# A change to a kernel

A Trainium2 kernel in raw Bass. Each change is traced through the code before it is run; then its result is given, and at the end why.

## The inputs

From the reference program:

~~~python
D_MODEL = 1024
BATCH = 1
SEQ = 256
DEPTH = 2
DEC_BATCH = 8
DEC_SEQ = 1
PAST_LEN = 1024
PAGE_SIZE = 128
N_A_LAYERS = DEPTH // 2
N_B_LAYERS = DEPTH - N_A_LAYERS
D_PLE = 256
D_FF = 2816
EPS = 1e-6
SSM_EXPAND = 2
D_INNER = SSM_EXPAND * D_MODEL
SSM_HEAD_DIM = 64
SSM_HEADS = D_INNER // SSM_HEAD_DIM
SSM_GROUPS = 8
HEADS_PER_GROUP = SSM_HEADS // SSM_GROUPS
D_STATE = 128
CONV_W = 4
CONV_DIM = D_INNER + 2 * SSM_GROUPS * D_STATE
SSD_CHUNK = 128
ATT_HEAD_DIM = 64
ATT_HEADS = D_MODEL // ATT_HEAD_DIM
ATT_KV_HEADS = 4
ATT_GROUP = ATT_HEADS // ATT_KV_HEADS
WINDOW = 128
Q_BLOCK = 128
ROPE_THETA = 10000.0
kernel_name = "yoco_mamba2_swa_sink_macaron_decoder_step"
F32 = jnp.float32
~~~

The reference program's inputs, by name, type and shape:

~~~text
x_prompt: float32 [1, 256, 1024]
x_sample: float32 [8, 1, 1024]
state_ssm: float32 [1, 8, 32, 64, 128]
state_conv: float32 [1, 8, 3, 4096]
cache_k: float32 [8, 128, 4, 64]
cache_v: float32 [8, 128, 4, 64]
p_prompt: float32 [2, 1, 256, 256]
p_sample: float32 [2, 8, 1, 256]
ffn1_norm: float32 [2, 1024]
ffn1_wi: float32 [2, 1024, 5632]
ffn1_wo: float32 [2, 2816, 1024]
mix_norm: float32 [2, 1024]
ffn2_norm: float32 [2, 1024]
ffn2_wi: float32 [2, 1024, 5632]
ffn2_wo: float32 [2, 2816, 1024]
ple_norm: float32 [2, 1024]
ple_gate: float32 [2, 1024, 1024]
ple_proj: float32 [2, 256, 1024]
ssm_in: float32 [1, 1024, 6176]
ssm_conv_w: float32 [1, 4, 4096]
ssm_conv_b: float32 [1, 4096]
ssm_dt_bias: float32 [1, 32]
ssm_a_log: float32 [1, 32]
ssm_d: float32 [1, 32]
ssm_norm: float32 [1, 2048]
ssm_out: float32 [1, 2048, 1024]
kv_norm: float32 [1024]
w_kv: float32 [1024, 512]
k_norm: float32 [64]
w_q: float32 [1, 1024, 1024]
q_norm: float32 [1, 64]
attn_sinks: float32 [1, 16]
w_o: float32 [1, 1024, 1024]
~~~

## The kernel

This version passes the check below. Parts that the changes do not touch are left out, as marked.

~~~python
from contextlib import ExitStack
import numpy as np
import concourse.bass as bass
from concourse import mybir
F32 = mybir.dt.float32
F32R = mybir.dt.float32r
ACT = mybir.ActivationFunctionType
ALU = mybir.AluOpType
AX = mybir.AxisListType
P = 128
D = 1024
KT = D // P
T = 256
SEQS = 8
N = T + SEQS
FT = 2816 // P
EPS = 1e-6
HEADS = 32
XT = 16
G = 8
# ... lines 21 to 43 left out
C_ID, C_TRI, C_ONE, C_BLK, C_ROT, C_COS, C_SIN, C_MASK = 0, 128, 256, 384, 512, 640, 640 + N, 640 + 2 * N
# ... lines 45 to 49 left out
V_CW, V_CB, V_D, V_NG, V_ALOG, V_DTB, V_KN, V_QN, V_SINKD, V_SINK = 72, 200, 232, 248, 264, 265, 266, 267, 268, 269
# ... lines 51 to 65 left out
GATE_AT = [19, 22, 26, 30, 36, 46, 48, 50]
NORM_AT = [t_ + 1 for t_ in GATE_AT]
ROOT_AT = [NORM_AT[3], NORM_AT[7]]
APPLY_AT = 43
SLOTS = ROOT_AT[1] + 1
SPREAD_AT = [7, 8]
H0_BUF = [0, 1, 2, 0, 1, 2, 1, 1]
H0_FIRST = {9: 1, 13: 2}
H0_NEXT = {0: 3, 1: 4, 2: 5, 4: 6, 6: 7}
def sin_bank(j):
    return j if j < 4 else j + 1 if j < 7 else (j + 1) % 2
def h0_turn(g):
    return H0_BUF[:g + 1].count(H0_BUF[g])
def late_unit(n):
    if n < 17:
        return U0["f2i0"] + 10 + 2 * n
    if n < 40:
        return U0["pp0"] + n - 17
    return U0["f1i1"] + 4 + 5 * (n - 40) // 3
PAIRS = 8
QUERY_BANK = [0, 1, 3, 1, 0, 1, 0, 1]
EMBED_BANK = [0, 1, 2, 4, 5, 2, 4, 5]
FIRST_EMBED_BANK = [4, 5, 6, 7] + [(A0["pp0"] + _m) % 4 for _m in range(4)]
def unit(base, i, j):
    return base + j + 4 * i, (base + j) // RING + i, (base + j) % RING
def trunk_kernel(nc, weights, xT, pT, cst, vec, convst, ssm0, kcT, vc_in, ck, cv,
                 y_out, ssm_p, conv_t, kv_p, ssm_s, conv_h, k_old, v_old, kv_new):
    dtx_rows = nc.dram_tensor("dtx_rows", (G, SEQS * 256), F32, kind="Internal").ap()
    stat_rows = nc.dram_tensor("stat_rows", (G, N), F32, kind="Internal").ap()
    with ExitStack() as ctx:
        def sb(name, shape, dt=F32):
            return ctx.enter_context(nc.sbuf_tensor(name, shape, dt))
        def sem(name):
            return ctx.enter_context(nc.semaphore(name))
        raw = sb("raw", [P, RING, UNIT])
        whi = sb("whi", [P, RING, UNIT], F32R)
        wlo = sb("wlo", [P, RING, UNIT], F32R)
        x = sb("x", [P, KT, N])
        xh = sb("xh", [P, KT, N], F32R)
        xl = sb("xl", [P, KT, N], F32R)
        sq = sb("sq", [P, KT * N])
        with nc.sbuf_tensor("under", [P, 2 * FT * N], F32) as under:
            h0buf = [under[:, o:o + 2048] for o in (0, 8 * N, 22 * N)]
# ... lines 109 to 115 stand in the diff
        hh = sb("hh", [P, FT, N], F32R)
        hl = sb("hl", [P, FT, N], F32R)
        xact = sb("xact", [P, CT, N])
        with nc.sbuf_tensor("xh2", [P, KT, N], F32R) as xh2, nc.sbuf_tensor("xl2", [P, KT, N], F32R) as xl2:
            pass
        zs = sb("zs", [P, XT, N])
        ph = sb("ph", [P, 2, N], F32R)
        pl = sb("pl", [P, 2, N], F32R)
        gu = sb("gu", [P, 4, N])
        rstd = sb("rstd", [P, N])
        cs = sb("cs", [P, NC_])
        vs = sb("vs", [P, NV])
        avec = sb("avec", [P, 1])
        gsq = sb("gsq", [P, 2, N])
        small = sb("small", [P, 1024])
        bank = [ctx.enter_context(nc.psum_tensor(f"bank{b}", [P, 512], F32)) for b in range(4)]
        scores_ = ctx.enter_context(nc.psum_tensor("bank45", [P, 2, 512], F32))
        bank += [scores_[:, 0, :], scores_[:, 1, :]]
        turned = ctx.enter_context(nc.psum_tensor("bank67", [P, 2, 512], F32))
        bank += [turned[:, 0, :], turned[:, 1, :]]
        ident, tri, ones = cs[:, C_ID:C_ID + P], cs[:, C_TRI:C_TRI + P], cs[:, C_ONE:C_ONE + P]
        eps = cs[:, C_EPS:C_EPS + 1]
        blk, rot = cs[:, C_BLK:C_BLK + P], cs[:, C_ROT:C_ROT + P]
        cosT, sinT, mask = cs[:, C_COS:C_COS + N], cs[:, C_SIN:C_SIN + N], cs[:, C_MASK:C_MASK + 384]
        sq3 = sq[:, :].rearrange("p (k n) -> p k n", k=KT)
        raw_landed = [sem(f"raw_landed{s}") for s in range(RING)]
        hi_ready = sem("hi_ready")
        lo_ready = sem("lo_ready")
        unit_used = sem("unit_used")
        a_free = sem("a_free")
        b_done = sem("b_done")
        b_free = sem("b_free")
        xh_ready = sem("xh_ready")
        xl_ready = sem("xl_ready")
        sq_ready = sem("sq_ready")
        sq_pair = sem("sq_pair")
        sums_done = sem("sums_done")
        std_ready = sem("std_ready")
        silu_done = sem("silu_done")
        h_ready = sem("h_ready")
        hh_ready = sem("hh_ready")
        hl_ready = sem("hl_ready")
        w_init = sem("w_init")
        x_half = [sem(f"x_half{h}") for h in range(2)]
        init = sem("init")
        p_landed = sem("p_landed")
        ph_ready = sem("ph_ready")
        pl_ready = sem("pl_ready")
        pj_done = sem("pj_done")
        sig_done = sem("sig_done")
        dve_step = sem("dve_step")
        pool_step = sem("pool_step")
        stored = sem("stored")
        x_final = sem("x_final")
        conv_first = sem("conv_first")
        conv_sum = sem("conv_sum")
        conv_act = sem("conv_act")
        dt_d_step = sem("dt_d_step")
# ... lines 174 to 179 stand in the diff
        pre_const = sem("pre_const")
        hist_ready = sem("hist_ready")
        tail_copied = sem("tail_copied")
        dec_prod = sem("dec_prod")
        dec_copied = sem("dec_copied")
        dec_sel = sem("dec_sel")
        dec_read = sem("dec_read")
        dec_y = sem("dec_y")
        dtx_tr = sem("dtx_tr")
        dtx_row = sem("dtx_row")
        dtx_out = sem("dtx_out")
        h0_landed = [sem(f"h0_landed{b}") for b in range(3)]
        h0_used = sem("h0_used")
        ssd_in = sem("ssd_in")
        ssd_diff = sem("ssd_diff")
        ssd_sel = sem("ssd_sel")
        ssd_read = sem("ssd_read")
        ssd_exp = sem("ssd_exp")
        ssd_mm = sem("ssd_mm")
        ssd_part = sem("ssd_part")
        ssd_carry = sem("ssd_carry")
        ssd_isc = sem("ssd_isc")
        ssd_tr = sem("ssd_tr")
        ssd_y = sem("ssd_y")
        tok_ready = sem("tok_ready")
        z_silu = sem("z_silu")
        gated = sem("gated")
        gated_sq = sem("gated_sq")
        gated_pair = sem("gated_pair")
        gated_sum = sem("gated_sum")
        gated_std = sem("gated_std")
        stat_ready = sem("stat_ready")
        stat_out = sem("stat_out")
        stat_in = sem("stat_in")
        gn_ready = sem("gn_ready")
        st_out = [sem("st_out0"), sem("st_out1")]
        conv_out = sem("conv_out")
        late_a_in = [sem("late_a_in0"), sem("late_a_in1")]
        late_b_in = [sem("late_b_in0"), sem("late_b_in1")]
        late_scaled = sem("late_scaled")
        late_outer = sem("late_outer")
        late_sum = sem("late_sum")
        late_out = [sem("late_out0"), sem("late_out1")]
        kvh_ready = sem("kvh_ready")
# ... lines 224 to 274 left out
        dact = sb("dact", [P, G, 4, SEQS])
# ... lines 276 to 319 left out
        def link(eng, step, count, ins):
            count[0] += 1
            ins.then_inc(step, 1)
            eng.wait_ge(step, count[0])
# ... lines 324 to 345 left out
        def _(pe):
# ... lines 347 to 426 left out
            def key_turn():
# ... lines 428 to 431 left out
                for c in range(2):
                    for n_ in range(2):
                        mm = pe.transpose(bank[5][:, 256 * c + 128 * n_:256 * c + 128 * n_ + 128], vf[:, n_, 128 * c:128 * c + 128], ident)
# ... lines 435 to 461 left out
            def transposes(t):
# ... lines 463 to 465 left out
                for b in range(2):
                    for n_ in range(3):
                        mm = pe.transpose(bank[6 + b][:, 128 * n_:128 * n_ + 128], probs[t % 2][:, b, 128 * n_:128 * n_ + 128], ident)
# ... lines 469 to 485 left out
            def decode_scores(kp):
# ... lines 487 to 491 left out
                for q in range(SEQS):
                    for b in range(2):
                        hs = slice(64 * b, 64 * b + 64)
                        c_ = 8 * q + 4 * kp
                        mm = pe.matmul(bank[b][:, c_:c_ + 4], kc[hs, kp, q, :], qf[hs, 4 * kp:4 * kp + 4, T + q], start=True, stop=True)
# ... lines 497 to 505 left out
            def decode_own():
                pe.wait_ge(dec_d, 2)
                pe.transpose(bank[0][:, 128:256], sTd, ident)
                pe.matmul(bank[0][0:64, 256:257], prod[0:64, 0:64], ones[0:64, 0:1], start=True, stop=True)
                pe.matmul(bank[1][64:128, 256:257], prod[64:128, 0:64], ones[64:128, 0:1], start=True, stop=True).then_inc(dec_p, 1)
            def decode_turn():
                pe.wait_ge(dec_d, 3)
                pe.transpose(bank[0][:, 128:256], dP[:, 0:128], ident)
                pe.matmul(bank[1][:, 128:256], ones, dgP, start=True, stop=True).then_inc(dec_p, 1)
            def decode_values():
                pe.wait_ge(dec_d, 4)
                for q in range(SEQS):
                    for kp in range(2):
                        for b in range(2):
                            c_ = 8 * q + 4 * kp
                            mm = pe.matmul(bank[0][64 * b:64 * b + 64, c_:c_ + 4], vc[:, q, 64 * (2 * kp + b):64 * (2 * kp + b) + 64],
                                           pTd[:, 64 * b + c_:64 * b + c_ + 4], start=True, stop=True)
# ... lines 523 to 607 left out
            def chunk_in(k):
                g, c = k // 2, k % 2
                r = slice(128 * c, 128 * c + 128)
                if c == 0:
                    pe.wait_ge(conv_act, 4 * g + 4)
                if k > 0:
                    pe.wait_ge(ssd_read, k)
                pe.matmul(bank[4][:, 0:128], xact[:, 16 + g, r], xact[:, 24 + g, r], start=True, stop=True)
                pe.transpose(bank[4][:, 128:256], xact[:, 16 + g, r], ident)
                pe.transpose(bank[4][:, 256:384], xact[:, 2 * g, r], ident)
                pe.transpose(bank[4][:, 384:512], xact[:, 2 * g + 1, r], ident).then_inc(ssd_in, 1)
                pe.wait_ge(ssd_sel, k + 1)
                if k > 1:
                    pe.wait_ge(ssd_exp, k - 1)
                if c == 1:
                    pe.wait_ge(dec_copied, [d_ < CHUNK_AT[g] + 1 for d_ in DEC_AT].count(True))
                if k == 0:
                    pe.wait_ge(pre_const, 1)
                diff = bank[5 + 2 * c][:, 0:512]
                pe.matmul(diff, diffLg[k % 2], diffR[c], start=True, stop=False)
                pe.matmul(diff, ident_r, mask_r.unsqueeze(1).to_broadcast([P, 4, P]), start=False, stop=True).then_inc(ssd_diff, 1)
            def chunk_out(k):
                g, c = k // 2, k % 2
                yb = bank[6]
                pe.wait_ge(ssd_mm, k + 1)
                if k == 0:
                    pe.wait_ge(pre_a, 3)
                if g >= 1 and c == 0:
                    pe.wait_ge(ssd_y, g)
                for h in range(4):
                    pe.matmul(yb[64 * (h % 2):64 * (h % 2) + 64, 256 * (h // 2) + 128 * c:256 * (h // 2) + 128 * c + 128],
                              xdt[k % 2][:, 64 * h:64 * h + 64], Dm[k % 2][:, 128 * h:128 * h + 128],
                              start=h < 2, stop=c == 0, skip_group_check=True)
                if k > 0:
                    pe.wait_ge(ssd_carry, k)
                mm = pe.matmul(bank[3][:, 0:256], cbb[k % 2][:, 128:256], xte[k % 2], start=True, stop=True)
                if c == 1:
                    mm = pe.matmul(bank[3][:, 256:512], xact[:, 24 + g, 128:256], h1, start=True, stop=True)
                mm.then_inc(ssd_part, 1)
            def add_inter(g):
                pe.wait_ge(ssd_isc, g + 1)
                for n_ in range(2):
                    mm = pe.matmul(bank[6][:, 256 * n_ + 128:256 * n_ + 256], isc[:, 128 * n_:128 * n_ + 128], ident,
                                   start=False, stop=True, skip_group_check=True)
# ... lines 652 to 664 stand in the diff
                pe.wait_ge(dec_prod, g + 1)
                if g > 0:
                    pe.wait_ge(dec_read, g)
# ... lines 668 to 677 stand in the diff
                    pe.wait_ge(gated_pair, g + 1)
                else:
                    pe.wait_ge(gated_sq, G)
                pe.wait_ge(dec_read, [d_ + 1 < NORM_AT[g] for d_ in DEC_AT].count(True))
                if g >= 4:
                    pe.wait_ge(gated_std, 1)
                rows = bank[2][32 * (g % 4):32 * (g % 4) + 32, 0:N]
                tiles = 1 if g < G - 1 else 2
                for k in range(tiles):
                    mm = pe.matmul(rows, ones[:, 0:32], gsq[:, k, :], start=k == 0, stop=k == tiles - 1)
                mm.then_inc(gated_sum, 1)
            def sin_unit(j):
                u, _, s = unit(U0["sin"], 0, j)
                out = bank[sin_bank(j)]
                pe.wait_ge(lo_ready, u + 1)
                if j < 7:
                    pe.wait_ge(b_free, sin_bank(j) + 1)
                else:
                    pe.wait_ge(a_free, A0["sin"] + (j - 2 if j < 9 else j + 3))
                for k in range(KT):
                    mm = split_products(out[:, 0:N], s, k, xh[:, k, :], xl[:, k, :], k == 0, k == KT - 1)
                mm.then_inc(unit_used, 1)
            def pre_tokens():
                pe.wait_ge(dt_a_step, 3)
                pe.transpose(bank[4][:, 0:64], dd[:, 0:128], ident[0:64, 0:64])
                pe.transpose(bank[4][:, 64:128], dd[:, 128:256], ident[0:64, 0:64]).then_inc(pre_p, 1)
            def pre_sums():
                pe.wait_ge(pre_d, 1)
                for c in range(2):
                    dta = da4[c][:, 0:HEADS]
                    pe.matmul(bank[5][:, 64 * c:64 * c + 32], tri, dta, start=True, stop=True)
                    pe.matmul(bank[5][:, 64 * c + 32:64 * c + 64], ones, dta, start=True, stop=True)
                    mm = pe.matmul(bank[2][:, 128 * c:128 * c + 128], da4[c], tri, start=True, stop=True)
                mm.then_inc(pre_p, 1)
                pe.wait_ge(pre_d, 2)
                pe.matmul(bank[7][:, 0:256], ones[32:64, :], dgl[32:64], start=True, stop=True)
                pe.matmul(bank[6][:, 0:256], ones[0:32, :], dgl[0:32], start=True, stop=True).then_inc(pre_p, 1)
            def dtx_rows_out():
                pe.wait_ge(b_free, 8 * 1 + 6)
                pe.wait_ge(dec_prod, G)
                pe.transpose(bank[5][:, 0:P], dtx_d[:, :, :, :].rearrange("p g s t -> p (g s t)"), ident).then_inc(dtx_tr, 1)
            ffn_in("f1i0", None)
            stage_b("f1o0", FT, "sin")
            for s_ in range(len(SIN)):
# ... lines 722 to 820 left out
        def _(act):
            steps = [0]
            def round_unit(u, q, s):
                act.wait_ge(raw_landed[s], q * 16 + 16)
                act.wait_ge(unit_used, u + 1)
                act.activation(whi[:, s, :], raw[:, s, :], ACT.Copy).then_inc(hi_ready, 1)
# ... lines 827 to 829 left out
            def late_outers(u):
                for n in range(8 * SEQS):
                    q, k = n // 8, n % 8
                    if k < 4 and late_unit(n) == u:
                        if k == 0:
                            act.wait_ge(late_b_in[q % 2], 16 * (q // 2 + 1))
                        for i in (2 * k, 2 * k + 1):
                            part = late_b(q)[:, 256 * i:256 * i + 256]
                            act.activation(part, part, ACT.Copy, scale=dact[:, q, 0, i:i + 1]).then_inc(late_outer, 1)
# ... lines 839 to 851 left out
            def high_x(m, gain, xh=xh):
                act.activation(xh[:, m, :], x[:, m, :], ACT.Copy, scale=vs[:, gain + m:gain + m + 1]).then_inc(xh_ready, 1)
# ... lines 854 to 869 left out
            def ffn_in(stage, out, ffn, aside=None, late_work=False, spread=None):
# ... lines 871 to 873 left out
                def round_h(i, p):
                    act.wait_ge(h_ready, FT * ffn + 2 * i + p + 1)
                    dst = hh[:, 2 * i + p, :] if isinstance(i, int) else hh[:, bass.ds(2 * i + p, 1), :].rearrange("p a n -> p (a n)")
                    act.activation(dst, gu[:, 2 * p + 1, :], ACT.Copy).then_inc(hh_ready, 1)
# ... lines 878 to 936 left out
            def split_p(layer):
                act.wait_ge(p_landed, 16 * (layer + 1))
                act.activation(ph[:, :, :], gsq[:, :, :], ACT.Copy).then_inc(ph_ready, 1)
# ... lines 940 to 942 left out
                if m % 4 == 0:
                    act.wait_ge(x_half[m // 4], 16)
                high_x(m, G_F1)
            for u in range(1, RING):
                round_unit(*unit(0, 0, u))
                for m in range(3 * u - 3, min(3 * u, KT)):
                    square_x(m)
            ffn_in("f1i0", "f1o0", 0)
            ahead_all("f1o0", FT)
            split_x(G_MIX, 0, "f1o0", FT)
            root("sin")
            ahead("sin", 0, 0)
            act.activation(avec[:, :], vs[:, V_ALOG:V_ALOG + 1], ACT.Exp).then_inc(dt_a_step, 1)
            act.wait_ge(dt_d_step, 2)
            act.activation(xact[:, 9, 0:66], xact[:, 9, 0:66], ACT.Exp).then_inc(dt_a_step, 1)
            act.preload_act_table(ACT.Silu)
            def tap_last(s_, c):
                act.wait_ge(a_free, A0["sin"] + s_ + 1 + 4)
                act.activation(xact[:, CONV_TILE[c], 0:T], xraw[:, c % 4, 3:3 + T], ACT.Identity,
                               scale=vs[:, V_CW + 3 * CT + c:V_CW + 3 * CT + c + 1], bias=vs[:, V_CB + c:V_CB + c + 1]).then_inc(conv_first, 1)
            def conv_silu(c):
                act.wait_ge(conv_sum, 3 * c + 3)
                act.activation(xact[:, CONV_TILE[c], 0:T], xact[:, CONV_TILE[c], 0:T], ACT.Silu).then_inc(conv_act, 1)
            def zsilu(s_, t):
                act.wait_ge(a_free, A0["sin"] + s_ + 1 + 4)
                act.activation(zs[:, t, :], zs[:, t, :], ACT.Silu).then_inc(z_silu, 1)
            def dec_silu(g):
                act.wait_ge(dec_sum, g + 1)
                act.activation(dact[:, g], dsum[g % 2], ACT.Silu).then_inc(dec_act, 1)
            def select(k):
                g, c = k // 2, k % 2
                if k == 1:
                    act.wait_ge(pre_d, 5)
                if k >= 2:
                    act.wait_ge(ssd_diff, k - 1)
                act.activation(diffLg[k % 2], diffL[c].bitcast(F32), ACT.Copy, scale=cs[:, C_SEL + g:C_SEL + g + 1]).then_inc(ssd_sel, 1)
            def decay_exp(k):
                if k + 1 < 2 * G:
                    select(k + 1)
                act.wait_ge(ssd_diff, k + 1)
                if k >= 2:
                    act.wait_ge(ssd_part, k - 1)
                act.activation(Dm[k % 2], bank[5 + 2 * (k % 2)][:, 0:512], ACT.Exp).then_inc(ssd_exp, 1)
            def copy_rows(g):
# ... lines 987 to 993 stand in the diff
            def gather_steps():
                act.wait_ge(dt_d_step, DT_STEPS)
                for q in range(4):
                    r, c = slice(32 * q, 32 * q + 32), slice(66 * q, 66 * q + 66)
                    act.activation(dd[0:32, c], xact[r, 8, 0:66], ACT.Copy)
                    ins = act.activation(dd[32:64, c], xact[r, 14, 0:66], ACT.Copy)
                ins.then_inc(dt_a_step, 1)
            for s_ in range(SLOTS):
                kind, i = SIN[s_] if s_ < len(SIN) else ("", 0)
                last, li = SIN[s_ - 1] if 0 < s_ <= len(SIN) else ("", 0)
                if 0 < s_ < len(SIN) and s_ != 5:
                    ahead("sin", 0, s_)
                if s_ == 4:
                    ahead("sin", 0, 5)
                if kind == "conv":
                    tap_last(s_, i)
                if s_ == 4:
                    gather_steps()
                if s_ == CHUNK_AT[0]:
                    decay_exp(1)
                    conv_silu(SIN[s_ - 2][1])
                if s_ - 1 in CHUNK_AT[1:]:
                    decay_exp(2 * CHUNK_AT.index(s_ - 1) + 1)
                if last == "conv" and s_ != CHUNK_AT[0] - 1:
                    conv_silu(li)
                if last == "z":
                    zsilu(s_ - 1, li)
                if s_ in DEC_SILU_AT:
                    dec_silu(DEC_SILU_AT.index(s_))
                if s_ in DEC_AT:
                    copy_rows(DEC_AT.index(s_))
                if s_ == PRE_AT + 3:
                    act.wait_ge(pre_p, 2)
                    act.activation(cum4, bank[2][:, 0:256], ACT.Copy).then_inc(pre_a, 1)
                if s_ == PRE_AT + 5:
                    act.wait_ge(pre_d, 4)
                    act.wait_ge(pre_const, 1)
                    select(0)
                    act.activation(tok[:, :, :, :], tok[:, :, :, :], ACT.Exp).then_inc(pre_a, 1)
                    act.wait_ge(pre_p, 3)
                    act.activation(da_bc[:, :, :], bank[6][:, 0:256], ACT.Exp)
                    for b in range(2):
                        hs = slice(64 * b, 64 * b + 64)
                        spread = lambda ps: ps[hs, 0:256].rearrange("p (s k b) -> p b k s", s=SEQS, b=2)[:, b]
                        act.activation(da_d[hs, :, :], spread(bank[6]), ACT.Exp)
                        ins = act.activation(dt_d[hs, :, :], spread(bank[7]), ACT.Copy)
                    ins.then_inc(pre_a, 1)
# ... lines 1041 to 1055 left out
                if 0 <= s_ - APPLY_AT < 8:
                    if s_ == APPLY_AT:
                        act.wait_ge(h0_used, 4)
                    high_z(s_ - APPLY_AT)
            act.wait_ge(h0_used, G)
# ... lines 1061 to 1068 left out
            def dtx_copy():
                act.wait_ge(dtx_tr, 1)
                act.activation(dtxt, bank[5][:, 0:P], ACT.Copy).then_inc(dtx_row, 1)
# ... lines 1072 to 1078 left out
            def kv_high(m):
                act.activation(xh[:, m, :], x[:, m, :], ACT.Copy, scale=vs[:, G_KV + m:G_KV + m + 1]).then_inc(kvh_ready, 1)
# ... lines 1081 to 1092 left out
            def embed_copy(n):
# ... lines 1094 to 1100 left out
                act.activation(pj[1][n], bank[EMBED_BANK[n]][:, 0:N], ACT.Copy).then_inc(a_free, 1)
# ... lines 1102 to 1114 left out
            def copy_turned(t):
                act.wait_ge(p_tr, t + 1)
                act.activation(probs_t[t % 2][:, :, :], turned[:, :, 0:384], ACT.Copy).then_inc(p_read, 1)
            def high_o(t):
                act.wait_ge(pv_done, t + 1)
                act.activation(hh[:, t, 0:T], bank[3][:, 0:T], ACT.Copy).then_inc(hh_ready, 1)
# ... lines 1121 to 1129 left out
            act.activation(vtok, bank[5][:, :].rearrange("p (c n) -> p c n", c=2), ACT.Copy).then_inc(v_tok, 1)
            act.activation(ident_r, ident, ACT.Copy)
            act.activation(mask_all, mask, ACT.Copy).then_inc(mask_ready, 1)
# ... lines 1133 to 1167 left out
            act.activation(hh[:, 0:KT, T:N], o32, ACT.Copy).then_inc(dec_o, 1)
# ... lines 1169 to 1178 left out
        def _(dve):
            steps = [0]
# ... lines 1181 to 1212 left out
            def row_factor(stage):
                dve.wait_ge(std_ready, NORM[stage] + 1)
                link(dve, dve_step, steps, dve.reciprocal(rstd[:, :], rstd[:, :]))
# ... lines 1216 to 1286 left out
            def gates(gate, layer, gain):
                def gated_add(j):
                    t_ = gu[:, j % 4, :]
                    dve.wait_ge(sig_done, KT * layer + j + 1)
                    link(dve, dve_step, steps, dve.tensor_tensor(t_, t_, pj[layer][j], ALU.mult))
# ... lines 1292 to 1311 left out
            def key_norm():
                dve.wait_ge(k_std, 1)
                link(dve, dve_step, steps, dve.reciprocal(gu[:, 2:4, :], gu[:, 2:4, :]))
# ... lines 1315 to 1317 left out
            def key_rope():
                dve.wait_ge(k_rot, 1)
                dve.tensor_tensor(gu[:, 2, :], bank[6][:, 0:N], sinT, ALU.mult)
                link(dve, dve_step, steps, dve.tensor_tensor(gu[:, 3, :], bank[7][:, 0:N], sinT, ALU.mult))
# ... lines 1322 to 1351 left out
            def dt_step(ins):
                link(dve, dt_d_step, n_dt, ins)
            def dt_take():
                dve.wait_ge(unit_used, U0["sin"] + 1 + RING)
                for q in range(4):
                    r, c = slice(32 * q, 32 * q + 32), slice(66 * q, 66 * q + 66)
                    ins = dve.tensor_tensor(t_[r], bank[0][r, c], rstd[r, c], ALU.mult)
                ins.then_inc(a_free, 1)
# ... lines 1360 to 1373 left out
            def dt_end():
                dt_step(dve.scalar_tensor_tensor(out=a_, in0=a_, scalar=1.0, in1=q_, op0=ALU.add, op1=ALU.mult))
                dt_step(dve.scalar_tensor_tensor(out=a_, in0=a_, scalar=2.0, in1=m_, op0=ALU.mult, op1=ALU.add))
                link(dve, dve_step, steps, dve.tensor_scalar(avec[:, :], avec[:, :], -1.0, None, ALU.mult))
# ... lines 1378 to 1396 left out
            def pre_tokens():
                dve.wait_ge(pre_p, 1)
                for c in range(2):
                    dve.tensor_copy(dtT[c], bank[4][:, 64 * c + 32:64 * c + 64])
                    ins = dve.tensor_copy(da4[c].rearrange("p (k h) -> p k h", k=4), bank[4][:, 64 * c:64 * c + 32].unsqueeze(1).to_broadcast([P, 4, HEADS]))
                ins.then_inc(pre_d, 1)
                for k in (0, 32):
                    ins = dve.tensor_tensor(dgl[k:k + 32], ident[k:k + 32, k:k + 32].unsqueeze(1).to_broadcast([32, SEQS, HEADS]),
                                            dd[k:k + 32, T:N].unsqueeze(2).to_broadcast([32, SEQS, HEADS]), ALU.mult)
                ins.then_inc(pre_d, 1)
            def pre_sums():
# ... lines 1408 to 1410 left out
                link(dve, dve_step, steps, dve.tensor_copy(tok[:, :, 2, :], cum_ps[:, :, 1, :]))
                dve.tensor_tensor(tok[:, :, 1, :], tok[:, :, 2, :], tok[:, :, 0, :], ALU.subtract).then_inc(pre_d, 1)
                dve.wait_ge(pre_a, 1)
                for k in (32, 96):
                    ins = dve.tensor_tensor(cum4[k:k + 32], bank[2][k:k + 32, 0:256], cum4[k:k + 32].bitcast(F32), ALU.subtract)
                link(dve, dve_step, steps, ins)
            def pre_diff(c):
                R = diffR[c].rearrange("p (k l) -> p k l", k=4)
                ind = lambda n0, n1: cs[n0:n1, C_IND:C_IND + 4].unsqueeze(2).to_broadcast([n1 - n0, 4, P])
                cum_ = cum4[:, P * c:P * c + P].bitcast(F32)
                dve.tensor_tensor(R[0:64], cum_[0:64].unsqueeze(1).to_broadcast([64, 4, P]), ind(0, 64), ALU.mult)
                ins = dve.tensor_scalar(diffL[c][64:128], cum_[64:128], -1.0, None, ALU.mult)
                ins.then_inc(pre_d, 1)
# ... lines 1424 to 1426 left out
            def decode_read(g):
# ... lines 1428 to 1432 left out
                c_ = N + 24 * g
                dve.tensor_tensor(w1[g % 2], bank[2][:, c_ + 16:c_ + 24].unsqueeze(1).to_broadcast([P, 2, SEQS]),
                                  dtx_d[:, g].rearrange("p s t -> p t s"), ALU.mult)
                dve.tensor_tensor(w2[g % 2], bank[2][:, c_:c_ + 16].rearrange("p (k s) -> p k s", k=2), da_d[:, 2 * g:2 * g + 2, :], ALU.mult).then_inc(dec_read, 1)
            def by_head(a):
                return a.rearrange("p (h w) -> p h w", h=4)
            def heads(a):
                return a.unsqueeze(2).to_broadcast([P, 4, 64])
# ... lines 1441 to 1450 left out
            def carry(k):
# ... lines 1452 to 1459 left out
                link(dve, dve_step, steps, dve.tensor_tensor(by_head(h1), by_head(h1), heads(tok[:, 1, 2, 4 * g:4 * g + 4]), ALU.mult))
# ... lines 1461 to 1463 left out
            def decay(k):
                dve.wait_ge(ssd_exp, k + 1)
                dve.wait_ge(ssd_read, k + 1)
                dve.tensor_tensor(by_head(Dm[k % 2]), by_head(Dm[k % 2]), cbb[k % 2][:, 0:128].unsqueeze(1).to_broadcast([P, 4, P]), ALU.mult).then_inc(ssd_mm, 1)
            def finish(g):
                dve.wait_ge(ssd_tr, g + 1)
                for n_ in range(2):
                    xt_ = xact[:, 2 * g + n_, 0:T]
                    ins = dve.scalar_tensor_tensor(out=xt_, in0=xt_, scalar=vs[:, V_D + 2 * g + n_:V_D + 2 * g + n_ + 1],
                                                   in1=bank[6][:, 256 * n_:256 * n_ + 256], op0=ALU.mult, op1=ALU.add)
                ins.then_inc(ssd_y, 1)
# ... lines 1475 to 1488 left out
            for s_ in range(SLOTS):
# ... lines 1490 to 1541 left out
                if 0 <= s_ - APPLY_AT < 8:
                    if s_ == APPLY_AT:
                        dve.wait_ge(stat_in, 16)
                        dve.wait_ge(h0_used, 6)
# ... lines 1546 to 1572 left out
            def decode_step(n_):
                dve.wait_ge(dec_p, n_)
                if n_ == 1:
                    dve.tensor_copy(sTd[:, 0:64], bank[0][:, 0:64])
                    dve.tensor_copy(sTd[:, 64:128], bank[1][:, 0:64]).then_inc(dec_d, 1)
                    dve.tensor_tensor(prod.rearrange("p (a b) -> p a b", a=2)[:, 0, :].rearrange("p (s k i) -> p s k i", s=SEQS, k=2),
                                      qf[:, :, T:N].rearrange("p (k i) s -> p s k i", k=2),
                                      kf[:, :, T:N].rearrange("p k s -> p s k").unsqueeze(3).to_broadcast([P, SEQS, 2, 4]), ALU.mult).then_inc(dec_d, 1)
                elif n_ == 2:
# ... lines 1582 to 1584 left out
                    link(dve, dve_step, steps, dve.tensor_scalar(dS[64:128, 128:129], bank[1][64:128, 256:257], row_r[64:128], None, ALU.mult))
                    link(dve, dve_step, steps, dve.tensor_reduce(dm[:, 0:1], dS, AX.X, ALU.max))
                    link(dve, dve_step, steps, dve.tensor_scalar(dm[:, 0:1], dm[:, 0:1], vs[:, V_SINKD:V_SINKD + 1], None, ALU.max))
# ... lines 1588 to 1590 left out
                else:
                    for b in range(2):
                        hs = slice(64 * b, 64 * b + 64)
                        od3 = od[hs, :].rearrange("p (s k i) -> p s k i", s=SEQS, k=2)
                        link(dve, dve_step, steps, dve.tensor_tensor(od3, bank[1][hs, 128 + 64 * b:192 + 64 * b].rearrange("p (s k i) -> p s k i", s=SEQS, k=2),
                                                                     vf[hs, :, T:N].rearrange("p k s -> p s k").unsqueeze(3).to_broadcast([64, SEQS, 2, 4]), ALU.mult))
                        ins = dve.tensor_tensor(o32[hs].rearrange("p (k i) s -> p s k i", k=2), od3,
                                                bank[0][hs, 0:64].rearrange("p (s k i) -> p s k i", s=SEQS, k=2), ALU.add)
                    ins.then_inc(dec_d, 1)
            def decode_prob():
                dve.wait_ge(dec_a, 1)
                link(dve, dve_step, steps, dve.tensor_tensor(dm[:, 4:5], dm[:, 2:3], dm[:, 3:4], ALU.add))
                link(dve, dve_step, steps, dve.reciprocal(dm[:, 4:5], dm[:, 4:5]))
                link(dve, dve_step, steps, dve.tensor_scalar(dP, dP, dm[:, 4:5], None, ALU.mult))
                dve.tensor_scalar(dgP, ident, dP[:, 128:129], None, ALU.mult).then_inc(dec_d, 1)
            def maxima(t):
# ... lines 1607 to 1609 left out
                link(dve, dve_step, steps, dve.tensor_reduce(mx[p][:, 2:4], scores_[:, :, 128:384], AX.X, ALU.max))
                dve.wait_ge(r_ready, t + 1)
                link(dve, dve_step, steps, dve.scalar_tensor_tensor(out=mx[p], in0=mx[p], scalar=-1.0, in1=r4[:, 4 * t:4 * t + 4], op0=ALU.mult, op1=ALU.mult))
# ... lines 1613 to 1615 left out
            def probabilities(t):
                p = t % 2
                dve.wait_ge(s_exp, t + 1)
                link(dve, dve_step, steps, dve.tensor_tensor(rr[p], rs[p], es[p], ALU.add))
                link(dve, dve_step, steps, dve.reciprocal(rr[p], rr[p]))
                dve.tensor_tensor(probs[p][:, :, 0:128], probs[p][:, :, 0:128], rr[p][:, 0:2].unsqueeze(2).to_broadcast([P, 2, 128]), ALU.mult)
                dve.tensor_tensor(probs[p][:, :, 128:384], probs[p][:, :, 128:384], rr[p][:, 2:4].unsqueeze(2).to_broadcast([P, 2, 256]), ALU.mult).then_inc(s_prob, 1)
# ... lines 1623 to 1625 left out
            dve.tensor_scalar(nsink.rearrange("p (t c b) -> p t c b", t=PAIRS, c=2),
                              vs[:, V_SINK:V_SINK + AH].rearrange("p (t b) -> p t b", t=PAIRS).unsqueeze(2).to_broadcast([P, PAIRS, 2, 2]), -1.0, None, ALU.mult)
# ... lines 1628 to 1666 left out
            probabilities(7)
            decode_prob()
            low_o(6)
            ahead("q", 0, 7)
            decode_step(3)
            ahead("pp1", 0, 0)
            decode_step(4)
            low_o(7)
            dve.wait_ge(dec_o, 1)
            dve.tensor_tensor(hl[:, 0:KT, T:N], o32, hh[:, 0:KT, T:N].bitcast(F32), ALU.subtract).then_inc(dec_l, 1)
            ahead("pp1", 0, 1)
            ahead_all("o", 8)
            add_b("o", 8, 1.0, G_F2 + 8, "f2i1")
            ffn_in("f2i1", "f2o1", 3)
            ahead_all("f2o1", FT)
            add_b("f2o1", FT, 0.5, G_PLE + 8, "pg1")
            gates("pg1", 1, None)
        @block.gpsimd
        def _(pool):
            steps = [0]
            def add_squares(stage):
                n = 7 * POOLED.index(stage)
                first = 8 * NORM[stage]
                for m in range(1, KT):
                    pool.wait_ge(sq_ready, first + m + 1)
                    if m > 1:
                        pool.wait_ge(sq_pair, n + m - 1)
                    pool.tensor_tensor(sq3[:, 0, :], sq3[:, 0, :], sq3[:, m, :], ALU.add).then_inc(sq_pair, 1)
            pool.wait_ge(unit_used, 6 + RING)
            pool.dma_start(k_old, ck).then_inc(old_out, 16)
            pool.wait_ge(unit_used, 14 + RING)
            pool.dma_start(v_old, cv).then_inc(old_out, 16)
            pool.wait_ge(init, 32)
            pool.dma_start(conv_h, convs[:, :, 1:3, :]).then_inc(conv_out, 16)
            add_squares("sin")
            pool.wait_ge(sums_done, 2)
            pool.dma_start(h0buf[0], ssm0[0]).then_inc(h0_landed[0], 16)
            taps = lambda k, g0, g1: vs[:, V_CW + CT * k + 4 * g0:V_CW + CT * k + 4 * g1].unsqueeze(2).to_broadcast([P, 4 * (g1 - g0), SEQS])
            link(pool, pool_step, steps, pool.tensor_tensor(hist, convs[:, :, 0, :], taps(0, 0, G), ALU.mult))
            link(pool, pool_step, steps, pool.tensor_tensor(hist, hist, vs[:, V_CB:V_CB + CT].unsqueeze(2).to_broadcast([P, CT, SEQS]), ALU.add))
            for k in (1, 2):
                link(pool, pool_step, steps, pool.tensor_tensor(hwork, convs[:, :, k, :], taps(k, 0, G), ALU.mult))
                ins = pool.tensor_tensor(hist, hist, hwork, ALU.add)
                if k == 1:
# ... lines 1711 to 1716 stand in the diff
                link(pool, pool_step, steps, pool.tensor_copy(diffR[c][64:128].rearrange("p (k l) -> p k l", k=4),
                                                              cs[64:128, C_IND:C_IND + 4].unsqueeze(2).to_broadcast([64, 4, P])))
                ins = pool.tensor_copy(diffL[c][0:64], ones[0:64])
                link(pool, pool_step, steps, ins) if c == 0 else ins.then_inc(pre_const, 1)
            pool.wait_ge(pre_const, 1)
            def tail_copy(s_, c):
                pool.wait_ge(a_free, A0["sin"] + s_ + 1 + 4)
                pool.tensor_copy(tailraw[:, c, :], xraw[:, c % 4, T:T + 3 + SEQS]).then_inc(tail_copied, 1)
            def dec_conv(g):
                pool.wait_ge(tail_copied, 4 * g + 4)
                if g >= 2:
                    pool.wait_ge(dec_act, g - 1)
                link(pool, pool_step, steps, pool.tensor_tensor(dsum[g % 2], tailraw[:, 4 * g:4 * g + 4, 3:3 + SEQS], taps(3, g, g + 1), ALU.mult))
# ... lines 1730 to 1735 stand in the diff
                pool.tensor_tensor(t1d[:, tiles, :], dact[:, g, 2:4, :], vs[:, V_D + 2 * g:V_D + 2 * g + 2].unsqueeze(2).to_broadcast([P, 2, SEQS]), ALU.mult)
                pool.tensor_tensor(dtx_d[:, g].rearrange("p s t -> p t s"), dact[:, g, 2:4, :], dt_d[:, tiles, :], ALU.mult)
                pool.tensor_tensor(bc_d[:, g, :], dact[:, g, 0, :], dact[:, g, 1, :], ALU.mult).then_inc(dec_prod, 1)
            def dec_outputs(g):
                tiles = slice(2 * g, 2 * g + 2)
                pool.wait_ge(dec_read, g + 1)
                link(pool, pool_step, steps, pool.tensor_tensor(t1d[:, tiles, :], t1d[:, tiles, :], w1[g % 2], ALU.add))
                pool.tensor_tensor(xact[:, tiles, T:N], t1d[:, tiles, :], w2[g % 2], ALU.add).then_inc(dec_y, 1)
            def pair_squares(g):
                pool.wait_ge(gated_sq, g + 1)
                pool.tensor_tensor(gsq[:, 0, :], gsq[:, 0, :], gsq[:, 1, :], ALU.add).then_inc(gated_pair, 1)
            def stats_out(b):
                pool.wait_ge(stat_ready, b + 1)
                pool.dma_start(stat_rows[4 * b:4 * b + 4, :], st[0:P:32, :]).then_inc(stat_out, 16)
            def stats_in(b):
                pool.wait_ge(stat_out, 16 * (b + 1))
                pool.dma_start(xact[:, 8 * b:8 * b + 8:2, :], stat_rows[4 * b:4 * b + 4, :].unsqueeze(0).to_broadcast([P, 4, N])).then_inc(stat_in, 16)
            for s_ in range(SLOTS):
                if s_ in NORM_AT[:G - 1]:
                    pair_squares(NORM_AT.index(s_))
                if s_ < len(SIN) and SIN[s_][0] == "conv":
                    tail_copy(s_, SIN[s_][1])
                if s_ in H0_FIRST:
                    n = H0_FIRST[s_]
                    pool.dma_start(h0buf[n], ssm0[n]).then_inc(h0_landed[n], 16)
                if s_ - 1 in DEC_AT:
                    g = DEC_AT.index(s_ - 1)
                    if g in H0_NEXT:
                        n = H0_NEXT[g]
                        pool.wait_ge(h0_used, g + 1)
                        pool.dma_start(h0buf[H0_BUF[n]], ssm0[n]).then_inc(h0_landed[H0_BUF[n]], 16)
                if s_ - 2 in DEC_AT:
                    dec_outputs(DEC_AT.index(s_ - 2))
                if s_ in DEC_CONV_AT:
                    dec_conv(DEC_CONV_AT.index(s_))
                if s_ in DEC_PROD_AT:
                    dec_products(DEC_PROD_AT.index(s_))
                for g in range(G):
                    if s_ == CHUNK_AT[g] + 4:
                        pool.wait_ge(ssd_carry, 2 * g + 2)
                        pool.dma_start(ssm_p[:, 256 * g:256 * g + 256], state[:, g % 2, :]).then_inc(st_out[g % 2], 16)
                if s_ == ROOT_AT[0] + 2:
                    stats_out(0)
                if s_ == ROOT_AT[0] + 3:
# ... lines 1780 to 1788 left out
            def late_load(q):
# ... lines 1790 to 1795 left out
                pool.dma_start(late_b(q), dtx_rows[q:q + 1, :].to_broadcast([P, SEQS * 256])).then_inc(late_b_in[q % 2], 16)
            def late_piece(n):
# ... lines 1798 to 1801 left out
                if k < 4:
                    if k == 0:
                        pool.wait_ge(late_a_in[q % 2], 16 * (q // 2 + 1))
                    pool.tensor_tensor(by_head(part), by_head(part), da_bc[:, 2 * k:2 * k + 2, 4 * q:4 * q + 4].unsqueeze(3).to_broadcast([P, 2, 4, 64]),
# ... lines 1806 to 1827 left out
            link(pool, pool_step, steps, pool.memset(minus_half, -0.5))
# ... lines 1829 to 1843 left out
            def inverse_root(r, m, u, n, done):
                link(pool, pool_step, steps, pool.tensor_tensor(r, m, minus_half[:, 0:n], ALU.pow))
                link(pool, pool_step, steps, pool.tensor_tensor(u, r, r, ALU.mult))
                link(pool, pool_step, steps, pool.tensor_tensor(u, u, m, ALU.mult))
                link(pool, pool_step, steps, pool.tensor_scalar(u, u, -0.5, 1.5, ALU.mult, ALU.add))
# ... lines 1849 to 1907 left out
def kernel(**inputs):
# ... lines 1909 to 1948 left out
    ins = {k: nc.dram_tensor(k, v_.shape, mybir.dt.from_np(v_.dtype), kind="ExternalInput").ap() for k, v_ in arrays.items()}
# ... lines 1950 to 1952 left out
    i = ins
# ... lines 1954 to 1969 left out
~~~

## The check

Each version is built for the chip and then run in the instruction-level simulator with its race detector on. The run must end, and the outputs must be finite and agree with the reference within bounds. A version can fail by a data race, a semaphore race, a deadlock, NaN or inf, wrong values, a read of memory that it has not written, or a refusal by the build. The simulator fills memory that was never written with NaN and refuses most reads of bytes that still belong to an earlier tile.

## Change 1, to the kernel above

~~~diff
--- before.py
+++ after.py
@@ -109,7 +109,8 @@
             xraw = under[:, 16 * N:16 * N + 4 * 268].rearrange("p (k n) -> p k n", k=4)
             cbb = [under[:, 16 * N + 1072 + 256 * b:16 * N + 1328 + 256 * b] for b in range(2)]
             isc = under[:, 40 * N:40 * N + 256]
-            crow = under[:, 40 * N + 256:40 * N + 768]
+            crow = under[:, 40 * N + 256:40 * N + 512]
+            c_pad = [under[:, 40 * N + 512 + 256 * b:40 * N + 768 + 256 * b] for b in range(2)]
             late_b5 = under[:, 36 * N:36 * N + 2048]
             probs = [under[:, 8 * N + 768 * b:8 * N + 768 * b + 768].rearrange("p (b n) -> p b n", b=2) for b in range(2)]
             probs_t = [under[:, 8 * N + 1536 + 768 * b:8 * N + 2304 + 768 * b].rearrange("p (b n) -> p b n", b=2) for b in range(2)]
@@ -174,6 +175,7 @@
         dt_a_step = sem("dt_a_step")
         dec_sum = sem("dec_sum")
         dec_act = sem("dec_act")
+        dec_pad = sem("dec_pad")
         pre_p = sem("pre_p")
         pre_d = sem("pre_d")
         pre_a = sem("pre_a")
@@ -652,13 +654,13 @@
                 mm.then_inc(ssd_tr, 1)
             def decode_rows(g):
                 pe.wait_ge(h0_landed[H0_BUF[g]], 16 * h0_turn(g))
-                pe.wait_ge(dec_act, g + 1)
+                pe.wait_ge(dec_pad, g + 1)
                 pe.wait_ge(ssd_exp, 2 * [c_ + 1 < DEC_AT[g] for c_ in CHUNK_AT].count(True))
                 if g > 0:
                     pe.wait_ge(dec_copied, g)
                 for q in range(SEQS):
-                    mm = pe.matmul(bank[7][32 * (q % 4):32 * (q % 4) + 32, 256 * (q // 4):256 * (q // 4) + 256],
-                                   dact[:, g, 1, q:q + 1].to_broadcast([P, 32]), h0buf[H0_BUF[g]][:, 256 * q:256 * q + 256], start=True, stop=True)
+                    mm = pe.matmul(bank[7][32 * (q % 4):32 * (q % 4) + 32, 0:256], c_pad[g % 2][:, 32 * q:32 * q + 32],
+                                   h0buf[H0_BUF[g]][:, 256 * q:256 * q + 256], start=q < 4, stop=q >= 4)
                 mm.then_inc(h0_used, 1)
             def decode_columns(g):
                 pe.wait_ge(dec_copied, g + 1)
@@ -668,10 +670,9 @@
                 if DEC_AT[g] + 1 > NORM_AT[3]:
                     pe.wait_ge(gated_std, 1)
                 c_ = N + 24 * g
-                for i in range(2):
-                    for t in range(2):
-                        pe.matmul(bank[2][:, c_ + 8 * t + 4 * i:c_ + 8 * t + 4 * i + 4], crow[:, 256 * i + 128 * t:256 * i + 128 * t + 128],
-                                  ident[:, 0:P:32], start=True, stop=True)
+                for t in range(2):
+                    pe.matmul(bank[2][:, c_ + 8 * t:c_ + 8 * t + 8], crow[:, 128 * t:128 * t + 128],
+                              ident.rearrange("p (j w) -> p w j", w=32)[:, 0:2, :], start=True, stop=True)
                 pe.matmul(bank[2][:, c_ + 16:c_ + 24], ones, bc_d[:, g, :], start=True, stop=True).then_inc(dec_sel, 1)
             def norm_sums(g):
                 if g < G - 1:
@@ -987,7 +988,7 @@
                 act.wait_ge(h0_used, g + 1)
                 if g > 0:
                     act.wait_ge(dec_sel, g)
-                act.activation(crow, bank[7][:, 0:512], ACT.Copy).then_inc(dec_copied, 1)
+                act.activation(crow, bank[7][:, 0:256], ACT.Copy).then_inc(dec_copied, 1)
             def high_z(t):
                 act.wait_ge(gn_ready, t + 1)
                 act.activation(hh[:, t, :], zs[:, t, :], ACT.Copy).then_inc(hh_ready, 1)
@@ -1711,6 +1712,8 @@
                     link(pool, pool_step, steps, ins)
             ins.then_inc(hist_ready, 1)
             pool.wait_ge(hist_ready, 1)
+            for b in range(2):
+                link(pool, pool_step, steps, pool.memset(c_pad[b], 0.0))
             pool.tensor_copy(ident_r, ident)
             link(pool, pool_step, steps, pool.tensor_scalar(mask_r, tri, -1.0, 1e30, ALU.add, ALU.mult))
             for c in range(2):
@@ -1730,6 +1733,11 @@
                 pool.tensor_tensor(dsum[g % 2], dsum[g % 2], hist[:, 4 * g:4 * g + 4, :], ALU.add).then_inc(dec_sum, 1)
             def dec_products(g):
                 pool.wait_ge(dec_act, g + 1)
+                if g >= 2:
+                    pool.wait_ge(h0_used, g - 1)
+                for i in range(2):
+                    ins = pool.tensor_copy(c_pad[g % 2][:, 129 * i:129 * i + 97:32], dact[:, g, 1, 4 * i:4 * i + 4])
+                ins.then_inc(dec_pad, 1)
                 if g == 0:
                     pool.wait_ge(pre_a, 3)
                 tiles = slice(2 * g, 2 * g + 2)
~~~

### Trace

1. The diff, hunk by hunk.
- `under`: `crow` shrinks to 256 columns; `c_pad`, two blocks of 256, is new.
- New semaphore `dec_pad`.
- `decode_rows`: the wait on `dec_act` becomes one on `dec_pad`; the stationary operand is a slice of `c_pad`; the output is `bank[7]` columns 0:256 only, with pairs of matmuls accumulating.
- `decode_columns`: four selections of 4 columns become two of 8 in `bank[2]`.
- `copy_rows`: reads 256 columns of `bank[7]`.
- Pool prologue: two linked memsets of `c_pad`.
- `dec_products`: a wait on `h0_used`, two copies into `c_pad`, an increment of `dec_pad`.

2. Placement. N = 264, so `under` has 2·22·264 = 11616 columns. `isc` is 10560–10816, `crow` 10816–11072, `c_pad[0]` 11072–11328, `c_pad[1]` 11328–11584. All lie inside `under`. SBUF does not grow.

3. Who else owns 11072–11584? `under` is released and `hh`, `hl` follow with the same total, so the columns fall in `hl`, offsets 5264–5776, tiles 19 to 21. Stage `f1o0` reads those tiles. Does the memset wait for that? The pool passes `pool.wait_ge(sums_done, 2)` first, the same wait that lets `h0buf[0]` overwrite `hh`. The second sums belong to stage `sin`, need the finished output of `f1o0`, and follow its matmuls on PE; the Trainium skill's TensorE page says matmuls end in program order. The memset is ordered.

4. Does the mixer's own output reach them? `high_z` writes `hh[:, t, :]`, and its low half goes to `hl` for at most 16 tiles, ending at 5808 + 4224 = 10032. That is below `isc`. Closed.

5. `late_b5` spans 9504–11552 and overlaps `c_pad`. Its DMA source is `dtx_rows`, derived from `dtx_rows_out`, whose transpose waits for `dec_prod` at G. The pool's last `c_pad` write stands before that increment. Are the PE reads finished too? The final rows precede `copy_rows(7)` and `decode_columns(7)`, and the older `crow` overlap needed the later of these events to be over. The waits in `late_load` are left out, but the load cannot hold valid rows before the PE transpose in the `dtx_rows` chain. The place of the call in PE order is also unprinted; a later position than the last decode rows is what its `dec_prod` wait indicates.

6. Contents of `c_pad`. For i = 0 the slice is 0:97:32, columns 0, 32, 64, 96, from `dact[:, g, 1, 0:4]`. For i = 1 it is 129:226:32, columns 129, 161, 193, 225, from entries 4:8. In blocks of 32 these are column 0 of q = 0..3 and column 1 of q = 4..7. Everything else is zero from the memset, and later trips rewrite the same positions, so the zeros stay. Four elements on each side; shapes agree.

7. `decode_rows`. q = 0 writes quadrant 0, columns 0:256, with start. Row 0 holds the product for q = 0, rows 1–31 hold zero. q = 1..3 start quadrants 1..3. Does the start for q = 1 clear q = 0's bits? The Trainium skill's PSUM page gives the zero region as bank times the quadrants written, and calls groups in different quadrants independent. q = 4 then adds to quadrant 0: row 0 gets zero added, row 1 gets q = 4's product. q = 7 does the same in quadrant 3. Every q + 4 names the same partitions and columns as the group that q opened, and closes it. A builder check that tracked groups by whole bank would object to the four open groups; no printed line shows such a rule.

8. Operands: `c_pad` and `h0buf` are both F32, K = 128, M = 32, 256 output columns, output partitions 0/32/64/96 as before. Legal.

9. `copy_rows` reads 128 partitions × 256 columns, all written by the eight matmuls. `crow` is 256 columns. No unwritten element is read.

10. `decode_columns`. `ident.rearrange("p (j w) -> p w j", w=32)[:, 0:2, :]` names columns 32j + w in order (w, j). Output column 4w + j selects crow row 32j + w. For w = 0 that is q = j; for w = 1 it is q = 4 + j. Thus the eight columns are q = 0..7, and block 8t holds half t. `decode_read` reads `c_:c_ + 16` as (k, s), unchanged in meaning. A three-dimensional moving operand against a flat output has the same element count, 8; `mask_r.unsqueeze(1).to_broadcast` shows the same form accepted. The columns stay within 264 + 24·7 + 24 = 456 < 512.

11. Reuse of `c_pad[g % 2]`. At g = 2 the pool waits for `h0_used` ≥ 1, which is `decode_rows(0)`. At g = 7 it waits for 6, which is `decode_rows(5)`. The right buffer each time. For g = 0 and 1 the memsets precede, each completed through `link`.

12. The increment sits only on the second copy. Can the first still be writing? Each Q7 core finishes its share of one instruction before the next, and completion needs all eight cores, so the second's completion covers the first. Both copies stay on their own partitions.

13. Was ordering lost with the `dec_act` wait? The pool waits for `dec_act` ≥ g + 1 before incrementing `dec_pad`, so the old order holds through the pool. That includes ACT's earlier reads of `bank[7]`, to the extent `dec_act` ordered them. The `ssd_exp` and `dec_copied` waits remain.

14. Deadlock. `decode_rows(g)` now needs the pool to reach `dec_products(g)`. The pool waits for `h0_used` ≥ g + 1 at slot `DEC_AT[g] + 1` for g in 0, 1, 2, 4, 6, and that branch stands ahead of `dec_products` in a slot. A cycle forms if `DEC_PROD_AT[g]` is later than `DEC_AT[g]`. `DEC_PROD_AT` is left out. `decode_columns(g)` already needs `dec_prod` at g + 1 about one slot after the rows, and the pool's `dec_outputs` comes two slots after; both fit products at or before the row slot, but do not prove it.

15. The opposite danger: `h0_used` ≥ g − 1 is asked before `dec_products(g)`; a cycle needs the products of g to run ahead of the rows of g − 2. Those rows depend on products of g − 2, earlier in the pool's order. PE's other waits at that slot cannot be checked fully, since the slot loop is left out. For g = 0 `dec_pad` is incremented before `pool.wait_ge(pre_a, 3)`, so no new wait on ACT arises there.

16. `dec_pad` has one incrementing engine and one waiter, values 1 to 8 in order. The new `pool_step` increments go through `link`, which counts them.

17. Weighing. Layout, accumulation and reuse all close. The riskiest access is the PE read of `c_pad`, closed by `pe.wait_ge(dec_pad, g + 1)`. What remains is the slot at which the products run, which could turn that wait into a cycle, and the group check over quadrants. No printed line shows either fault, so the forecast is a pass, with deadlock the likeliest alternative.

Verdict before the run: it passes the check (chance of passing: 72 in 100).

### Result

The version passed the check. It also gave the right result on a Trainium2 chip.

## Why change 1 passed

A near version failed with a data race:

~~~text
PsumBankConflict: PSUM bank conflict (core 0): PE WRITE(bank2) and the earlier PE WRITE(bank2) both use PSUM bank 2, partitions 0-31, and nothing orders them: the earlier instruction is PE instruction #2075 and engine PE is only synchronized with PE instructions through #2042. PSUM collision: two Tensor Engine matmuls from different row tiles (stationary operands at SBUF partitions 0 and 32, tiling mode 32x128) write the same PSUM bank quadrant (partitions 0-127 and 0-127) without ordering. The PE array runs different row tiles of one tiling mode concurrently; on trn2 this is NRT error 1004 (PSUM_COLLISION) at 4 or more fp32 columns per matmul and silently wrong sums at 1-2 columns.
[cut]
~~~

From that version to this one (the hunks that bear on the fault; 4 others are left out):

~~~diff
--- before.py
+++ after.py
@@ -653,11 +655,11 @@
             def decode_rows(g):
                 pe.wait_ge(h0_landed[H0_BUF[g]], 16 * h0_turn(g))
-                pe.wait_ge(dec_act, g + 1)
+                pe.wait_ge(dec_pad, g + 1)
                 pe.wait_ge(ssd_exp, 2 * [c_ + 1 < DEC_AT[g] for c_ in CHUNK_AT].count(True))
                 if g > 0:
                     pe.wait_ge(dec_copied, g)
                 for q in range(SEQS):
-                    mm = pe.matmul(bank[7][32 * (q % 4):32 * (q % 4) + 32, 256 * (q // 4):256 * (q // 4) + 256],
-                                   dact[:, g, 1, q:q + 1].to_broadcast([P, 32]), h0buf[H0_BUF[g]][:, 256 * q:256 * q + 256], start=True, stop=True)
+                    mm = pe.matmul(bank[7][32 * (q % 4):32 * (q % 4) + 32, 0:256], c_pad[g % 2][:, 32 * q:32 * q + 32],
+                                   h0buf[H0_BUF[g]][:, 256 * q:256 * q + 256], start=q < 4, stop=q >= 4)
                 mm.then_inc(h0_used, 1)
             def decode_columns(g):
@@ -669,9 +671,7 @@
                     pe.wait_ge(gated_std, 1)
                 c_ = N + 24 * g
-                for i in range(2):
-                    for t in range(2):
-                        for q in range(4):
-                            pe.transpose(bank[2][:, c_ + 8 * t + 4 * i + q:c_ + 8 * t + 4 * i + q + 1],
-                                         crow[32 * q:32 * q + 1, 256 * i + 128 * t:256 * i + 128 * t + 128], ident[32 * q:32 * q + 1, 32 * q:32 * q + 1])
+                for t in range(2):
+                    pe.matmul(bank[2][:, c_ + 8 * t:c_ + 8 * t + 8], crow[:, 128 * t:128 * t + 128],
+                              ident.rearrange("p (j w) -> p w j", w=32)[:, 0:2, :], start=True, stop=True)
                 pe.matmul(bank[2][:, c_ + 16:c_ + 24], ones, bc_d[:, g, :], start=True, stop=True).then_inc(dec_sel, 1)
             def norm_sums(g):
@@ -1713,4 +1713,6 @@
             ins.then_inc(hist_ready, 1)
             pool.wait_ge(hist_ready, 1)
+            for b in range(2):
+                link(pool, pool_step, steps, pool.memset(c_pad[b], 0.0))
             pool.tensor_copy(ident_r, ident)
             link(pool, pool_step, steps, pool.tensor_scalar(mask_r, tri, -1.0, 1e30, ALU.add, ALU.mult))
~~~

The place that could most easily break is `decode_columns`, where results standing on partitions 0, 32, 64 and 96 of `crow` (after the change also 1, 33, 65 and 97) are gathered into neighbouring columns of `bank[2]`. The near version transposed one partition at a time, `crow[32 * q:32 * q + 1, ...]`, so its stationary operands started at different row tiles while each output covered all 128 partitions of the same bank. The message reports this: partitions 0 and 32, mode 32x128, bank 2. The pair is likely the q = 0 and q = 1 transposes, since only the partitions are named. Each output was one column, the range for which the message and the PSUM page both give silently wrong sums; no chip run of the near version is shown.

The rule, from that page and the message: different row tiles of one tiling mode must not write one bank quadrant at once, and PE program order does not keep them apart.

Here `crow[:, 128 * t:128 * t + 128]` contracts over all 128 partitions, and the strided `ident` selects the rows, so no row tiles exist. The kernel before the change was protected likewise by `ident[:, 0:P:32]`.

In `decode_rows` only column tiles differ, which that page allows. The selection also multiplies unselected rows by zero, so they must be finite: `pool.memset(c_pad[b], 0.0)` makes them zero.

The trace in hindsight. Step 10 came nearest to deciding it: it showed that columns 4w + j select row 32j + w of `crow`, but it never asked about row tiles writing `bank[2]`, the hazard of the near version. Step 8 noted K = 128 only for `decode_rows`. The pass settles the group check of step 7 for this build, and the cycles of steps 14 and 15 on the simulated schedule; those two rested on the left-out `DEC_PROD_AT` and slot loop. Step 5 rested on the left-out `late_load` and on a guess about PE order, and step 3 on the left-out `NORM` order. The run reported no race there.

To carry over. When a change gathers rows from several 32-partition groups into one PSUM bank with TensorE, check where each stationary operand starts: slices at different row groups that write the same bank quadrant in one tiling mode collide unless a wait or an explicit drain orders them, while a full 128-partition contraction with a selection matrix does not, provided the unselected rows are finite.
